# Moving the branch A norm and the branch C mixture out of the output projection and into passes that run beside the last B projections

A Trainium2 kernel in Tile, reviewed for correctness before it was run.

## The reference

~~~python
import math
import jax
import jax.numpy as jnp
from jax import lax
import numpy as np
D_MODEL = 1024
BATCH = 1
SEQ = 1024
DEPTH = 1
HEAD_DIM = 64
A_HEADS = D_MODEL // 4 // HEAD_DIM
A_QK_DIM = HEAD_DIM // 2
B_HEADS = D_MODEL // 2 // HEAD_DIM
C_HEADS = D_MODEL // 4 // HEAD_DIM
C_PAIRS = ((128, 1), (512, 4), (2048, 16))
C_GROUPS = len(C_PAIRS)
A_W = A_HEADS * HEAD_DIM
B_W = B_HEADS * HEAD_DIM
C_W = C_HEADS * HEAD_DIM
MIX_W = A_W + B_W + C_W
A_OFF = 0
B_OFF = A_OFF + 3 * A_W
F_OFF = B_OFF + 3 * B_W
C_OFF = F_OFF + B_HEADS
N_IN = C_OFF + 3 * C_GROUPS * C_W
D_FF = 4 * D_MODEL
N_BUCKETS = 32
MAX_DISTANCE = 2048
N_BIAS_HEADS = A_HEADS + C_GROUPS * C_HEADS
Q_BLOCK = 128
NORM_EPS = 1e-6
NEG_INF = -1e30
kernel_name = "hybrid_diff_fox_dilated_trunk"
def rmsnorm(x, g):
    xf = x.astype(jnp.float32)
    y = xf * lax.rsqrt(jnp.mean(xf * xf, axis=-1, keepdims=True) + NORM_EPS)
    return (y * g.astype(jnp.float32)).astype(x.dtype)
def t5_bucket(dist):
    max_exact = N_BUCKETS // 2
    d = jnp.maximum(dist, 0)
    df = jnp.maximum(d, 1).astype(jnp.float32)
    large = max_exact + (jnp.log(df / max_exact) / math.log(MAX_DISTANCE / max_exact)
                         * (N_BUCKETS - max_exact)).astype(jnp.int32)
    large = jnp.minimum(large, N_BUCKETS - 1)
    return jnp.where(d < max_exact, d, large)
def diff_attention(q, k, v, lam, lam_init, sub_g, bias_a):
    bsz, seq = q.shape[0], q.shape[1]
    scale = A_QK_DIM ** -0.5
    kpos = jnp.arange(seq)
    def block(i):
        q0 = i * Q_BLOCK
        qb = lax.dynamic_slice_in_dim(q, q0, Q_BLOCK, axis=1)
        dist = (q0 + jnp.arange(Q_BLOCK))[:, None] - kpos[None, :]
        bias = jnp.transpose(bias_a[t5_bucket(dist)], (2, 0, 1)).astype(jnp.float32)
        logits = jnp.einsum('bqhcd,bkhcd->bchqk', qb, k).astype(jnp.float32) * scale + bias
        logits = jnp.where(dist >= 0, logits, NEG_INF)
        p = jax.nn.softmax(logits, axis=-1)
        a = p[:, 0] - lam * p[:, 1]
        return jnp.einsum('bhqk,bkhd->bqhd', a.astype(v.dtype), v)
    out = lax.map(block, jnp.arange(seq // Q_BLOCK))
    out = jnp.moveaxis(out, 0, 1).reshape(bsz, seq, A_HEADS, HEAD_DIM)
    return rmsnorm(out, sub_g) * (1.0 - lam_init)
def forgetting_attention(q, k, v, f_logit):
    bsz, seq = q.shape[0], q.shape[1]
    scale = HEAD_DIM ** -0.5
    log_f = jax.nn.log_sigmoid(f_logit.astype(jnp.float32))
    cum = jnp.transpose(jnp.cumsum(log_f, axis=1), (0, 2, 1))
    kpos = jnp.arange(seq)
    def block(i):
        q0 = i * Q_BLOCK
        qb = lax.dynamic_slice_in_dim(q, q0, Q_BLOCK, axis=1)
        cq = lax.dynamic_slice_in_dim(cum, q0, Q_BLOCK, axis=2)
        causal = (q0 + jnp.arange(Q_BLOCK))[:, None] >= kpos[None, :]
        decay = cq[:, :, :, None] - cum[:, :, None, :]
        logits = jnp.einsum('bqhd,bkhd->bhqk', qb, k).astype(jnp.float32) * scale + decay
        logits = jnp.where(causal, logits, NEG_INF)
        p = jax.nn.softmax(logits, axis=-1)
        return jnp.einsum('bhqk,bkhd->bqhd', p.astype(v.dtype), v)
    out = lax.map(block, jnp.arange(seq // Q_BLOCK))
    return jnp.moveaxis(out, 0, 1).reshape(bsz, seq, B_HEADS, HEAD_DIM)
def dilated_attention(q, k, v, bias_c):
    bsz, seq = q.shape[0], q.shape[1]
    scale = HEAD_DIM ** -0.5
    qs = [q[:, :, g] for g in range(C_GROUPS)]
    ks = [k[:, :, g] for g in range(C_GROUPS)]
    vs = [v[:, :, g] for g in range(C_GROUPS)]
    def block(i):
        q0 = i * Q_BLOCK
        qpos = q0 + jnp.arange(Q_BLOCK)
        outs, lses = [], []
        for g, (window, dil) in enumerate(C_PAIRS):
            n_keys = window // dil + 1
            dist = jnp.arange(n_keys) * dil
            kidx = qpos[:, None] - dist[None, :]
            valid = kidx >= 0
            kidx = jnp.maximum(kidx, 0)
            kg = jnp.take(ks[g], kidx, axis=1)
            vg = jnp.take(vs[g], kidx, axis=1)
            qg = lax.dynamic_slice_in_dim(qs[g], q0, Q_BLOCK, axis=1)
            bias = bias_c[t5_bucket(dist), g * C_HEADS:(g + 1) * C_HEADS]
            logits = (jnp.einsum('bqhd,bqkhd->bhqk', qg, kg).astype(jnp.float32) * scale
                      + jnp.transpose(bias).astype(jnp.float32)[None, :, None, :])
            logits = jnp.where(valid[None, None], logits, NEG_INF)
            m = jnp.max(logits, axis=-1, keepdims=True)
            e = jnp.exp(logits - m)
            s = jnp.sum(e, axis=-1, keepdims=True)
            outs.append(jnp.einsum('bhqk,bqkhd->bqhd', (e / s).astype(vg.dtype), vg))
            lses.append((m + jnp.log(s))[..., 0])
        alpha = jax.nn.softmax(jnp.stack(lses, axis=0), axis=0)
        alpha = jnp.transpose(alpha, (0, 1, 3, 2))[..., None]
        return jnp.sum(alpha * jnp.stack(outs, axis=0).astype(jnp.float32), axis=0)
    out = lax.map(block, jnp.arange(seq // Q_BLOCK))
    return jnp.moveaxis(out, 0, 1).reshape(bsz, seq, C_HEADS, HEAD_DIM).astype(q.dtype)
def setup_inputs(seed: int = 0) -> dict:
    key = jax.random.key(seed)
    ks = jax.random.split(key, 16)
    L, D = DEPTH, D_MODEL
    def nrm(k, shape, s):
        return jax.random.normal(k, shape, jnp.float32) * s
    return {
        'x': nrm(ks[0], (BATCH, SEQ, D), 1.0),
        'norm1_g': 1.0 + nrm(ks[1], (L, D), 0.02),
        'w_in': nrm(ks[2], (L, D, N_IN), D ** -0.5),
        'b_f': 2.0 + nrm(ks[3], (L, B_HEADS), 0.1),
        'lam_q1': nrm(ks[4], (L, A_QK_DIM), 0.1),
        'lam_k1': nrm(ks[5], (L, A_QK_DIM), 0.1),
        'lam_q2': nrm(ks[6], (L, A_QK_DIM), 0.1),
        'lam_k2': nrm(ks[7], (L, A_QK_DIM), 0.1),
        'diff_norm_g': 1.0 + nrm(ks[8], (L, HEAD_DIM), 0.02),
        'w_o': nrm(ks[9], (L, MIX_W, D), MIX_W ** -0.5),
        'norm2_g': 1.0 + nrm(ks[10], (L, D), 0.02),
        'w_1': nrm(ks[11], (L, D, D_FF), D ** -0.5),
        'w_2': nrm(ks[12], (L, D_FF, D), D_FF ** -0.5),
        'rel_bias': nrm(ks[13], (N_BUCKETS, N_BIAS_HEADS), 0.5),
        'final_g': 1.0 + nrm(ks[14], (D,), 0.02),
    }
def reference(x, norm1_g, w_in, b_f, lam_q1, lam_k1, lam_q2, lam_k2, diff_norm_g,
              w_o, norm2_g, w_1, w_2, rel_bias, final_g):
    bsz, seq = x.shape[0], x.shape[1]
    bias_a = rel_bias[:, :A_HEADS]
    bias_c = rel_bias[:, A_HEADS:]
    for l in range(DEPTH):
        h = rmsnorm(x, norm1_g[l])
        proj = jnp.einsum('bsd,dn->bsn', h, w_in[l])
        qa = proj[..., A_OFF:A_OFF + A_W].reshape(bsz, seq, A_HEADS, 2, A_QK_DIM)
        ka = proj[..., A_OFF + A_W:A_OFF + 2 * A_W].reshape(bsz, seq, A_HEADS, 2, A_QK_DIM)
        va = proj[..., A_OFF + 2 * A_W:B_OFF].reshape(bsz, seq, A_HEADS, HEAD_DIM)
        lam_init = 0.8 - 0.6 * math.exp(-0.3 * l)
        lam = (jnp.exp(jnp.sum(lam_q1[l].astype(jnp.float32) * lam_k1[l].astype(jnp.float32)))
               - jnp.exp(jnp.sum(lam_q2[l].astype(jnp.float32) * lam_k2[l].astype(jnp.float32)))
               + lam_init)
        out_a = diff_attention(qa, ka, va, lam, lam_init, diff_norm_g[l], bias_a)
        qb = proj[..., B_OFF:B_OFF + B_W].reshape(bsz, seq, B_HEADS, HEAD_DIM)
        kb = proj[..., B_OFF + B_W:B_OFF + 2 * B_W].reshape(bsz, seq, B_HEADS, HEAD_DIM)
        vb = proj[..., B_OFF + 2 * B_W:F_OFF].reshape(bsz, seq, B_HEADS, HEAD_DIM)
        f_logit = proj[..., F_OFF:C_OFF] + b_f[l]
        out_b = forgetting_attention(qb, kb, vb, f_logit)
        qc = proj[..., C_OFF:C_OFF + C_GROUPS * C_W].reshape(bsz, seq, C_GROUPS, C_HEADS, HEAD_DIM)
        kc = proj[..., C_OFF + C_GROUPS * C_W:C_OFF + 2 * C_GROUPS * C_W].reshape(bsz, seq, C_GROUPS, C_HEADS, HEAD_DIM)
        vc = proj[..., C_OFF + 2 * C_GROUPS * C_W:N_IN].reshape(bsz, seq, C_GROUPS, C_HEADS, HEAD_DIM)
        out_c = dilated_attention(qc, kc, vc, bias_c)
        mixed = jnp.concatenate([out_a.reshape(bsz, seq, A_W).astype(x.dtype),
                                 out_b.reshape(bsz, seq, B_W).astype(x.dtype),
                                 out_c.reshape(bsz, seq, C_W).astype(x.dtype)], axis=-1)
        x = x + jnp.einsum('bsm,md->bsd', mixed, w_o[l])
        h2 = rmsnorm(x, norm2_g[l])
        u = jnp.square(jax.nn.relu(jnp.einsum('bsd,df->bsf', h2, w_1[l])))
        x = x + jnp.einsum('bsf,fd->bsd', u, w_2[l])
    return rmsnorm(x, final_g)
_drawn_inputs = setup_inputs
def setup_inputs(seed=0):
    import zlib
    import numpy as np
    out = dict(_drawn_inputs(seed))
    spreads = {}
    factors = {'norm1_g': 3.124,
     'b_f': 2.948,
     'lam_q1': 2.78,
     'lam_k1': 3.419,
     'lam_q2': 6.747,
     'lam_k2': 6.459,
     'diff_norm_g': 7.68,
     'norm2_g': 3.423,
     'final_g': 2.9}
    for name, (base, spread) in spreads.items():
        noise = np.random.default_rng([zlib.crc32(name.encode()), seed]).standard_normal(out[name].shape)
        drawn = base * np.exp(spread * noise) if base else spread * noise
        out[name] = jnp.asarray(drawn.astype(out[name].dtype))
    for name, factor in factors.items():
        out[name] = (out[name] * factor).astype(out[name].dtype)
    return out
~~~

## The kernel before

This version passed the check below.

Parts that the change does not touch are left out, as marked.

~~~python
import math
from contextlib import ExitStack
import numpy as np
import concourse.bass as bass
import concourse.tile as tile
from concourse import bass_utils, mybir
from concourse._compat import with_exitstack
F32 = mybir.dt.float32
F32R = mybir.dt.float32r
AF = mybir.ActivationFunctionType
ALU = mybir.AluOpType
PSUM = bass.MemoryType.PSUM
DRAM = bass.MemoryType.DRAM
P = 128
S = 1024
DM = 1024
DFF = 4096
NB = 8
NEG = -1e30
EPS = 1e-6
BIG = 3e38
ORDER = "C00 C01 A00 C10 A01 C11 A02 C20 A03 B02 C21 B03 B00 B01"
PACE = {"C00": 1.0, "C01": 0.78, "A00": 0.239, "C10": 0.75, "A01": 0.552, "C11": 0.829, "A02": 0.243, "C20": 1.15, "A03": 0.116, "C21": 0.224, "B02": 0.69, "B03": 0.373, "B00": 0.474, "B01": 0.917}
BUBBLE = 4.12
AHEAD = 2
BT = 3
TURNS = {"A": 30, "B": 1, "C": 1}
LAG = 2
STEP = {"s": 0.8, "t": 1.8, "o": 0.7}
A_OFF = 0
B_OFF = 768
F_OFF = 2304
C_OFF = 2312
DILS = (1, 4, 16)
VA = 1151
VC = 383
VG3 = 127
VOFF = (VA, VA + VC, VA + 2 * VC)
VL = VA + 2 * VC + VG3
# ... lines 40 to 45 left out
def _onehot():
# ... lines 47 to 58 left out
    return oh
def dap(ap, offset, dims):
    return bass.AP(tensor=ap.tensor, offset=ap.offset + offset, ap=dims)
@with_exitstack
def trunk_kernel(ctx, tc, x, norm1_g, w_in, b_f, lam_q1, lam_k1, lam_q2, lam_k2,
                 diff_norm_g, w_o, norm2_g, w_1, w_2, rel_bias, final_g, onehot, out):
    nc = tc.nc
    V, G, A, T = nc.vector, nc.gpsimd, nc.scalar, nc.tensor
# ... lines 67 to 70 left out
    def pool(name, bufs, space=None):
        kw = {} if space is None else dict(space=space)
        return ctx.enter_context(tc.tile_pool(name=name, bufs=bufs, **kw))
# ... lines 74 to 88 left out
    def htile(shape, dt, name):
        return hp.tile(shape, dt, tag="h", name=name)
    def utile(shape, dt, name):
        return up.tile(shape, dt, tag="u", name=name)
    def ptile(shape, dt, name):
        return pp.tile(shape, dt, tag="p", name=name)
    def qtile(shape, dt, name):
        return qp.tile(shape, dt, tag="q", name=name)
    def wtile(shape, dt, name):
        return wp.tile(shape, dt, tag="w", name=name)
    def rtile(shape, name):
        return rp.tile(shape, F32, tag="r", name=name)
    def vtile(shape, dt, name):
        return vp.tile(shape, dt, tag="v", name=name)
    def ttile(shape, name):
        return tp.tile(shape, F32, tag="t", name=name)
    def stile(shape, name, bufs=None):
        kw = {} if bufs is None else dict(bufs=bufs)
        return sp.tile(shape, F32, tag=name, name=name, **kw)
    state = {}
    warm = const.tile([P, 1], F32, name="warm")
    G.memset(warm, 1.0)
    A.activation(warm, warm, AF.Sqrt)
    ident = const.tile([P, P], F32, name="ident")
# ... lines 113 to 115 left out
    ident_r = const.tile([P, P], F32R, name="ident_r")
# ... lines 117 to 121 left out
    above_r = const.tile([P, P], F32R, name="above_r")
    V.tensor_copy(above_r, above)
    def newton_rsqrt(y, t, w, eng):
        eng.tensor_tensor(w, y, y, op=ALU.mult)
        eng.tensor_tensor(w, w, t, op=ALU.mult)
        eng.tensor_scalar(w, w, -0.5, 1.5, op0=ALU.mult, op1=ALU.add)
        eng.tensor_tensor(y, y, w, op=ALU.mult)
    def row_rstd(src, junk):
        ss = stile([P, 1], "ss", 3)
        A.activation(junk, src, AF.Square, accum_out=ss)
        return rstd(ss)
    def rstd(ss):
        t = stile([P, 1], "nt", 3)
        V.tensor_scalar(t, ss, 1.0 / DM, EPS, op0=ALU.mult, op1=ALU.add)
        y = stile([P, 1], "ny", 3)
        w = stile([P, 1], "nw", 3)
        A.activation(w, t, AF.Sqrt)
        V.reciprocal(y, w)
        newton_rsqrt(y, t, w, V)
        return y
    def bcast_row(vec, n, name):
        t = ttile([P, n], name)
        dma(t, dap(vec, 0, [[0, P], [1, n]]))
        return t
    def norm_transpose(sb, src, g_bc, dst, name):
        xh = ptile([P, DM], F32, name)
        y = row_rstd(src, xh)
        V.scalar_tensor_tensor(xh, src, y, g_bc, op0=ALU.mult, op1=ALU.mult)
        half, c0 = sb // 4, (sb % 4) * P
        for q in range(2):
            pt = ps_t.tile([P, 512], F32, tag="t", name="pt")
# ... lines 153 to 161 left out
    def split_tiles(name):
        return [[[htile([P, 2, 512], F32R, f"{name}{l}{h}{k}") for k in range(4)]
                 for h in range(2)] for l in range(2)]
    hT = split_tiles("hT")
    rep = [None] * 4
    def bias_vectors():
        rb = const.tile([33, 16], F32, name="rb")
        G.memset(rb[32:33, :], NEG)
        dma(rb[0:32, :], rel_bias)
        vec_d = dp.tile([16, VL], F32, name="vec_d")
        for c in range(2):
# ... lines 173 to 176 left out
            for c2 in range(0, n, 512):
                n2 = min(512, n - c2)
                pv = ps_o.tile([P, 512], F32, tag="o", name="pv")
                T.matmul(pv[:16, :n2], rb, oh[:, c2:c2 + n2], start=True, stop=True)
                V.tensor_copy(vs[:, c2:c2 + n2], pv[:16, :n2])
            dma(vec_d[:, 1024 * c:1024 * c + n], vs[:, :n])
        yield
        for r in (1, 0, 2, 3):
            off, n, r0, rows = ((0, VA, 0, P), (VOFF[0], VC, 4, P), (VOFF[1], VC, 8, P),
                                (VOFF[2], VG3, 12, 64))[r]
            t = dp.tile([rows, 4, n], F32, name=f"rep{r0}")
            dma(t[:, :, :], dap(vec_d[:, :], r0 * VL + off, [[0, rows], [VL, 4], [1, n]]))
            rep[r] = t
            yield
    def toeplitz(dst, r, h, n, rows, width):
        a = rep[r][:, :, :]
        dma(dst, dap(a, h * n + rows - 1, [[4 * n - 1, rows], [1, width]]))
    lam_init = 0.8 - 0.6 * math.exp(-0.3 * 0)
    dg2 = const.tile([P, 1], F32, name="dg2")
    nlam = const.tile([P, 1], F32, name="nlam")
    bf_bc = const.tile([P, 8], F32, name="bf_bc")
    def small_operands():
        lams = ttile([P, 6, 32], "lams")
        for i, v in enumerate((lam_q1, lam_k1, lam_q2, lam_k2)):
            dma(lams[:, i, :], dap(v, 0, [[0, P], [1, 32]]))
        for hh in range(2):
            dma(dg2[hh * 64:(hh + 1) * 64, :], dap(diff_norm_g, 0, [[1, 64], [1, 1]]))
        dma(bf_bc, dap(b_f, 0, [[0, P], [1, 8]]))
        V.tensor_scalar(dg2, dg2, 1.0 - lam_init, None, op0=ALU.mult)
        ldot = const.tile([P, 2], F32, name="ldot")
        for i in range(2):
            V.tensor_tensor_reduce(out=lams[:, 4 + i, :], in0=lams[:, 2 * i, :], in1=lams[:, 2 * i + 1, :],
                                   scale=1.0, scalar=0.0, op0=ALU.mult, op1=ALU.add,
                                   accum_out=ldot[:, i:i + 1])
        lexp = const.tile([P, 2], F32, name="lexp")
        A.activation(lexp, ldot, AF.Exp)
        V.tensor_tensor(nlam, lexp[:, 0:1], lexp[:, 1:2], op=ALU.subtract)
        V.tensor_scalar(nlam, nlam, lam_init, -1.0, op0=ALU.add, op1=ALU.mult)
    mix_d = dp.tile([768, S], F32, name="mix_d")
    def load_split(src_rows, shape, name, alloc=wtile):
        raw = rtile(shape, "raw")
        dma(raw, src_rows)
        wh = alloc(shape, F32R, name + "h")
        wl = alloc(shape, F32R, name + "l")
        A.activation(wh, raw, AF.Copy)
        G.tensor_tensor(wl, raw, wh.bitcast(F32), op=ALU.subtract)
        return wh, wl
    def proj_T(cols, between=None):
        ws = [load_split(w_in[:, c0:c0 + P].rearrange("(k p) n -> p k n", p=P), [P, 8, P], "wq")
              for c0, _ in cols]
        for half in range(2):
            for (wh, wl), (_, evac) in zip(ws, cols):
                ps = ps_d.tile([P, 512], F32, tag="d", name="psd")
                for k in range(8):
                    hh = hT[0][half][k // 2][:, k % 2, :]
                    hl = hT[1][half][k // 2][:, k % 2, :]
                    T.matmul(ps, wh[:, k, :], hh, start=(k == 0), stop=False)
                    T.matmul(ps, wh[:, k, :], hl, start=False, stop=False)
                    T.matmul(ps, wl[:, k, :], hh, start=False, stop=(k == 7))
                    if k == 7:
                        evac(ps, half)
                    yield 0.65
            if half == 0 and between is not None:
                between()
    def v_weights(c0, nv, alloc=wtile):
        return [load_split(w_in[kh * 512:(kh + 1) * 512, c0:c0 + nv].rearrange("(k p) n -> p k n", p=P),
                           [P, 4, nv], "wv", alloc) for kh in range(2)]
    def v_block(ws, vt, sb, nf=0, f_out=None, box={}):
# ... lines 245 to 247 left out
        if sb % 4 == 0:
            for p in range(2):
                vt[p].append(vtile([P, 4, 256], F32R, "vt"))
        if sb % per == 0:
            box["ps"] = ps_d.tile([P, 512], F32, tag="d", name="psd")
# ... lines 253 to 263 left out
        if sb % per == per - 1:
# ... lines 265 to 272 left out
            if nf:
                V.tensor_tensor(f_out[:, sb, :], ps[:, 256:264], bf_bc, op=ALU.add)
        yield 0.65
    def proj_v(c0, nf=0, f_out=None):
        ws = v_weights(c0, 256 + nf)
        vt, box = [[], []], {}
        for sb in range(NB):
            yield from v_block(ws, vt, sb, nf, f_out, box)
        return vt
    def proj_A(c0, scale, dst):
        hi = utile([P, S], F32R, "ahi")
        lo = utile([P, S], F32R, "alo")
        def evac(ps, half):
            cs = slice(half * 512, (half + 1) * 512)
            A.activation(hi[:, cs], ps, AF.Copy, scale=scale)
            V.scalar_tensor_tensor(lo[:, cs], ps, scale, hi[:, cs].bitcast(F32),
                                   op0=ALU.mult, op1=ALU.subtract)
        yield from proj_T([(c0, evac)])
        dma(dst[:, 0, :], hi.bitcast(F32))
        dma(dst[:, 1, :], lo.bitcast(F32))
    def stack_A(src, u, keys):
        st = utile([P, S], F32R, "sa")
        base = 64 * u * S
        for r in range(2):
            dims = [[2 * S, 32], [0, 2], [1, S]] if keys else [[S, 64], [1, S]]
            dma(st[64 * r:64 * r + 64, :].bitcast(F32), dap(src, base + (r * S if keys else 0), dims))
        return st
    def permuted(ps_rows, dst_rows, half, dil):
# ... lines 301 to 306 left out
    def stack_q(dil):
        qs = [utile([P, S], F32R, "qs") for _ in range(2)]
        def evac(ps, half):
            for hh in range(2):
                own, oth = slice(hh * 64, hh * 64 + 64), slice(64 - hh * 64, 128 - hh * 64)
                i, o = permuted(ps[own, :], qs[hh][own, :], half, dil)
                A.activation(o, i, AF.Copy, scale=0.125)
                i, o2 = permuted(ps[own, :], qs[hh][oth, :], half, dil)
                V.scalar_tensor_tensor(o2, i, 0.125, o.bitcast(F32), op0=ALU.mult, op1=ALU.subtract)
        return qs, evac
    def stack_k(dil):
        kh, kl = [], []
        for hh in range(2):
            kh.append(utile([P, S], F32R, "kh"))
            kl.append(utile([P, S], F32R, "kl"))
            G.memset(kl[hh][64 - hh * 64:128 - hh * 64, :].bitcast(F32), 0.0)
        def evac(ps, half):
            for hh in range(2):
                own = slice(hh * 64, hh * 64 + 64)
                i, o = permuted(ps[own, :], kh[hh][own, :], half, dil)
                A.activation(o, i, AF.Copy)
                i, o2 = permuted(ps[own, :], kl[hh][own, :], half, dil)
                V.tensor_tensor(o2, i, o.bitcast(F32), op=ALU.subtract)
        return kh, kl, evac
    def project_qk(cq, ck, dil, between=None):
        qs, evac_q = stack_q(dil)
        if between is None:
            yield from proj_T([(cq, evac_q)])
        kh, kl, evac_k = stack_k(dil)
        if between is None:
            yield from proj_T([(ck, evac_k)])
        else:
            yield from proj_T([(cq, evac_q), (ck, evac_k)], between)
        for hh, t in enumerate(kh):
            own, oth = slice(hh * 64, hh * 64 + 64), slice(64 - hh * 64, 128 - hh * 64)
# ... lines 342 to 345 left out
    def transposed(blocks):
        n = P * len(blocks)
        pt = ps_t.tile([P, 512], F32, tag="t", name="pt")
# ... lines 349 to 357 left out
    def out_sum(po, n, dst, view=lambda a: a):
        u = stile([64, 256], "u", 2)
        A.activation(u[:, :n], po[64:128, :n], AF.Copy)
        V.tensor_tensor(dst, view(po[0:64, :n]), view(u[:, :n]), op=ALU.add)
    def pv_block(po, cols, vt, kb, h, pT, c0, n, first, last):
        lhs = vt[kb // 4][:, kb % 4, h * P:(h + 1) * P]
        for part in range(2):
            T.matmul(po[:, cols:cols + n], lhs, pT[part][:, c0:c0 + n],
                     start=(first and part == 0), stop=(last and part == 1))
    def causal_pv(ip, rows, vt, h, dst):
        po = ps_o.tile([P, 512], F32, tag="o", name="po")
# ... lines 369 to 388 left out
    def softmax_row(pt, mats, table, wq, acc, total, mask=False):
        for ch in range((wq + 511) // 512):
            n = min(512, wq - 512 * ch)
            s = ps_s.tile([P, 512], F32, tag="s", name="s")
# ... lines 393 to 406 left out
    def store_rows(st, n, dsts):
        pst = ps_t.tile([P, 512], F32, tag="t", name="pt")
# ... lines 409 to 414 left out
    sa_d = dp.tile([4, S], F32, name="sa_d")
    aqk_d = dp.tile([2, 2, P, 2, S], F32, name="aqk_d")
# ... lines 417 to 423 left out
    def table_A(h):
        t = tables["A", 0, h] = ttile([P, S], "tab")
        toeplitz(t, 0, h, VA, P, S)
    def attend_A(h, qk, vt):
        qs, ks = qk
        p, hh = h // 2, h % 2
        box = {}
        def before(ip):
# ... lines 432 to 454 left out
            return rows
        def after(ip, rows):
            orow = box["oa"][hh * 64:(hh + 1) * 64, :]
            yield from causal_pv(ip, rows, vt[p], hh, orow[:, ip * 256:(ip + 1) * 256])
# ... lines 459 to 465 left out
    oc_d = dp.tile([3, 2, P, S], F32, name="oc_d")
    st_d = dp.tile([3, 2, 4, S], F32, name="st_d")
    co_d = dp.tile([3, 4, S], F32, name="co_d")
# ... lines 469 to 471 left out
    def store_vC(g, vn, half):
        for p in range(2):
            if half == 0:
                vc_d[g, p] = dp.tile([S, 256], F32, name=f"v_d{g}{p}")
# ... lines 476 to 508 left out
    def attend_C(g, p, qk, vt):
# ... lines 510 to 527 left out
        def before(hh, ip):
            if hh == 0 and ip == 0:
                setup()
            if g < 2:
                pt = qtile([P, 2, 256], F32, "prow")
                s = ps_s.tile([P, 512], F32, tag="s", name="s")
# ... lines 534 to 542 left out
            else:
                pt = qtile([P, 4, P], F32, "prow")
                s = ps_s.tile([P, 512], F32, tag="s", name="s")
# ... lines 546 to 551 left out
        def after(hh, ip, pt):
            orow = box["oc"][hh * 64:(hh + 1) * 64, :]
            if g < 2:
# ... lines 555 to 561 left out
                po = ps_o.tile([P, 512], F32, tag="o", name="po")
# ... lines 563 to 571 left out
            else:
                pT = transposed([pt[:, j, :] for j in range(4)])
                yield "t"
                po = ps_o.tile([P, 512], F32, tag="o", name="po")
# ... lines 576 to 593 left out
    def coefs_C():
# ... lines 595 to 598 left out
        for g in range(3):
            for t, tile_ in ((0, cm), (1, cs)):
# ... lines 601 to 607 left out
                for h in range(4):
                    dma(d[8 * h:8 * h + 8, :].rearrange("p (r j) -> p r j", r=dl),
                        dap(st_d[g, t, h:h + 1, :], 0, [[nj, 8], [S // dl, dl], [1, nj]]))
                nat[t][g] = d.rearrange("p (r j) -> p j r", r=dl)
        def view(g, a):
# ... lines 613 to 616 left out
        for g in range(3):
            e = ce[:, g, :]
            V.tensor_tensor(view(g, e), nat[0][g], view(g, nmin), op=ALU.subtract)
            A.activation(e, e, AF.Exp, scale=-1.0)
            if g == 0:
                V.tensor_tensor(view(g, tot), view(g, e), nat[1][g], op=ALU.mult)
            else:
                V.tensor_tensor(view(g, tmp), view(g, e), nat[1][g], op=ALU.mult)
                V.tensor_tensor(tot, tot, tmp, op=ALU.add)
        V.reciprocal(tmp, tot)
        for g in range(3):
            V.tensor_tensor(ce[:, g, :], ce[:, g, :], tmp, op=ALU.mult)
            dma(co_d[g].rearrange("h (q n) -> (h q) n", n=P), ce[:, g, :])
    rb_d = dp.tile([8, S], F32, name="rb_d")
    ncum_d = dp.tile([8, S], F32, name="ncum_d")
    def decay_B(fl):
        f = fl.rearrange("p b h -> p (b h)")
        lx = qtile([P, 512], F32, "lx")
        t = [lx[:, 64 * i:64 * (i + 1)] for i in range(4)]
        V.scalar_tensor_tensor(t[0], f, -1.0, f, op0=ALU.mult, op1=ALU.max)
        A.activation(t[0], t[0], AF.Exp, scale=-1.0)
        V.tensor_scalar(t[1], t[0], 1.0, None, op0=ALU.add)
        V.tensor_scalar(t[2], t[1], -1.0, None, op0=ALU.add)
        V.tensor_tensor(t[2], t[0], t[2], op=ALU.subtract)
        V.reciprocal(t[3], t[1])
        V.tensor_tensor(t[2], t[2], t[3], op=ALU.mult)
        A.activation(t[1], t[1], AF.Ln)
        V.tensor_tensor(t[1], t[1], t[2], op=ALU.add)
        V.scalar_tensor_tensor(t[0], f, 0.0, t[1], op0=ALU.min, op1=ALU.subtract)
        lf = t[0].rearrange("p (b h) -> p b h", h=8)
        pre = t[3].rearrange("p (b h) -> p b h", h=8)
        V.memset(pre[:, 0, :], 0.0)
        for b in range(1, NB):
            V.tensor_tensor(pre[:, b, :], pre[:, b - 1, :], lf[:, b - 1, :], op=ALU.add)
        tri = lx[:, 256:512].rearrange("p (t q) -> p t q", t=2)
        G.memset(tri, 1.0)
        G.affine_select(out=tri[:, 0, :], in_=tri[:, 0, :], pattern=[[1, P]], compare_op=ALU.is_ge,
                        fill=0.0, base=0, channel_multiplier=-1)
        pc = ps_o.tile([P, 512], F32, tag="o", name="po")
        T.matmul(pc[:, :64], tri[:, 0, :], t[0], start=True, stop=False)
        T.matmul(pc[:, :64], tri[:, 1, :], t[3], start=False, stop=True)
        V.tensor_copy(t[1], pc[:, :64])
        pt = ps_t.tile([P, 512], F32, tag="t", name="pt")
        T.transpose(pt[:64, :P], t[1], ident)
        nr = qtile([64, P], F32, "nr")
        A.activation(nr, pt[:64, :P], AF.Copy, scale=-1.0)
        dma(dap(ncum_d[:, :], 0, [[P, NB], [S, 8], [1, P]]), nr)
    def project_B(p, between=None):
        return project_qk(B_OFF + p * P, B_OFF + 512 + p * P, 1, between)
    def table_B(h):
        t = tables["B", h] = ttile([P, S], "nck")
        dma(t, dap(ncum_d[:, :], h * S, [[0, P], [1, S]]))
    def decay_table(h, ip):
        nck = tables["B", h]
        wd, c0 = (2 * ip + 2) * P, 2 * ip * P
        dec = ttile([P, S], "dec")
        ref = stile([P, 1], "ref", 3)
        V.tensor_scalar(ref, nck[:, c0:c0 + 1], -1.0, None, op0=ALU.mult)
        G.tensor_scalar(dec[:, :wd], nck[:, :wd], ref, 1.0, op0=ALU.add, op1=ALU.mult)
        return dec
    def attend_B(p, qk, vt):
        qs, kh, kl = qk
        box = {}
        def before(hh, ip):
            h = 2 * p + hh
            if ip == 0:
                if hh == 0:
                    box["ob"] = ttile([P, S], "ob")
                    box["st"] = stile([P, 2, NB], "stb", 2)
                    box["dec"] = decay_table(h, 0)
            rows = []
            dec = box["dec"]
            if (hh, ip) == (0, 2):
                table_B(h + 1)
            for qi in (2 * ip, 2 * ip + 1):
                wq = (qi + 1) * P
                acc = stile([P, 2], "accb", 6)
                pt = prow(wq)
                yield from softmax_row(pt, qk_mats(qs, kh, kl, hh, slice(qi * P, (qi + 1) * P)),
                                       dec, wq, acc, box["st"][:, hh, qi:qi + 1], mask=True)
                rows.append(pt)
                if qi % 2 == 0 and (hh, ip) != (1, 3):
                    box["dec"] = decay_table(h + ip // 3, (ip + 1) % 4)
            return rows
        def after(hh, ip, rows):
            h, ob = 2 * p + hh, box["ob"]
            orow = ob[hh * 64:(hh + 1) * 64, :]
            yield from causal_pv(ip, rows, vt[p % 2], hh, orow[:, ip * 256:(ip + 1) * 256])
            if ip == 3:
                dma(mix_d[256 + h * 64:256 + (h + 1) * 64, :], orow)
            if ip == 3 and hh == 1:
                st = box["st"].rearrange("p h b -> p (h b)")
                V.reciprocal(st, st)
                store_rows(st, 16, [rb_d[2 * p:2 * p + 2].rearrange("h (b q) -> (h b) q", q=P)])
        for hh in range(2):
            for ip in range(4):
                yield ((lambda hh=hh, ip=ip: before(hh, ip)),
                       (lambda rows, hh=hh, ip=ip: after(hh, ip, rows)))
    def bcast_heads(src, first, cs):
        t = htile([P, 2, 512], F32, "hb")
        for hh in range(2):
            dma(t[hh * 64:(hh + 1) * 64], dap(src, (first + hh) * S + cs.start,
                                              [[0, 64], [2 * S, 2], [1, 512]]))
        return t
    def raw_mixed(src, cs, name):
        t = htile([P, 2, 512], F32, name)
        dma(t, src[:, cs].rearrange("(m p) s -> p m s", p=P))
        return t
    def mixed_A(cs):
        o = raw_mixed(mix_d[0:256], cs, "oa")
        t = bcast_heads(sa_d[:, :], 0, cs)
        w = htile([P, 2, 512], F32, "naw")
        yield
        G.tensor_tensor(w, o, o, op=ALU.mult)
        yield
        for m in range(2):
            pm = ps_d.tile([P, 512], F32, tag="d", name="psd")
            T.matmul(pm, state["half_ones"], w[:, m, :], start=True, stop=True)
            V.tensor_tensor(t[:, m, :], t[:, m, :], pm, op=ALU.add)
        y = htile([P, 2, 512], F32, "nay")
        A.activation(y, t, AF.Ln)
        A.activation(y, y, AF.Exp, scale=-0.5)
        yield
        newton_rsqrt(y, t, w, V)
        V.scalar_tensor_tensor(o, o, dg2, y, op0=ALU.mult, op1=ALU.mult)
        return o
    def mixed_B(mp, cs):
        o = raw_mixed(mix_d[256 * mp:256 * (mp + 1)], cs, "ob")
        r = bcast_heads(rb_d[:, :], 4 * (mp - 1), cs)
        yield
        G.tensor_tensor(o, o, r, op=ALU.mult)
        return o
    def mixed_C(cs):
        os_, cb = [], []
        for g in range(3):
            os_.append(htile([P, 2, 512], F32, "oc"))
            dma(os_[g], oc_d[g][:, :, cs].rearrange("m p s -> p m s"))
            cb.append(bcast_heads(co_d[g], 0, cs))
        yield
        for g, (o, c) in enumerate(zip(os_, cb)):
            for m in range(2):
                V.tensor_tensor(o[:, m, :], o[:, m, :], c[:, m, :], op=ALU.mult)
                if g:
                    V.tensor_tensor(os_[0][:, m, :], os_[0][:, m, :], o[:, m, :], op=ALU.add)
        return os_[0]
    def mixed(mp, half):
        cs = slice(half * 512, (half + 1) * 512)
        o = yield from mixed_A(cs) if mp == 0 else mixed_C(cs) if mp == 3 else mixed_B(mp, cs)
        yield
        hi = htile([P, 2, 512], F32R, "mxh")
        lo = htile([P, 2, 512], F32R, "mxl")
        A.activation(hi, o, AF.Copy)
        V.tensor_tensor(lo, o, hi.bitcast(F32), op=ALU.subtract)
        return hi, lo
    def wo_tiles(mp, alloc):
        return [load_split(w_o[m * P:(m + 1) * P, :], [P, DM], "wo", alloc)
                for m in (2 * mp, 2 * mp + 1)]
    x1, xa = [], []
    def out_proj(sb, mx, wo, src, dst):
        s0 = (sb % 4) * P
        for dh in range(2):
            cs = slice(dh * 512, (dh + 1) * 512)
            ps = ps_d.tile([P, 512], F32, tag="d", name="psd")
            for i, (wh, wl) in enumerate(wo):
                hi, lo = mx[0][:, i, s0:s0 + P], mx[1][:, i, s0:s0 + P]
                T.matmul(ps, hi, wh[:, cs], start=(i == 0), stop=False)
                T.matmul(ps, hi, wl[:, cs], start=False, stop=False)
                T.matmul(ps, lo, wh[:, cs], start=False, stop=(i == 1))
                if i == 0:
                    yield 0.65
            V.tensor_tensor(dst[:, cs], src[:, cs], ps, op=ALU.add)
            yield 0.65
    mx, staged = {}, {}
    def advance(mp, half):
        gen = staged.setdefault((mp, half), mixed(mp, half))
        try:
            next(gen)
        except StopIteration as e:
            mx[mp, half] = e.value
    def first_part():
        advance(3, 0)
    def out_proj_parts():
        needs = {0: [u for u in sched if u[0] == "A"] + [sched[-2]],
                 2: [("B", 0, 2), ("B", 0, 3)], 1: sched}
        parts = (3, 0, 2, 1)
        steps = {(3, 1): [(3, 1)], (0, 0): [(0, 1)], (0, 1): [(0, 1)], (0, 2): [(0, 1)], (0, 3): [(0, 1)]}
        steps.update({(3, sb): [(0, 0)] for sb in range(2, 7)})
        steps[3, 7] = [(0, 1)]
        for mp, nxt, sb in ((0, 2, 4), (2, 1, AHEAD)):
            later = max(sb + 1, 4)
            for half, first in ((0, sb), (1, later)):
                for k in range(3):
                    steps.setdefault((mp, first + k), []).append((nxt, half))
        advance(3, 0)
        advance(3, 1)
        wo = wo_tiles(3, wtile)
        yield BUBBLE / 2
        advance(3, 0)
        advance(3, 1)
        for sb in range(NB):
            x1.append(htile([P, DM], F32, "x1"))
            dma(x1[sb], x[sb * P:(sb + 1) * P, :])
        yield BUBBLE / 2
        for i, mp in enumerate(parts[:3]):
            nxt = parts[i + 1]
            for sb in range(NB):
                for q, half in steps.get((mp, sb), ()):
                    if (q, half) not in staged and half == 0:
                        while not done.issuperset(needs[q]):
                            yield None
                        if q == 0:
                            h1 = state["half_ones"] = const.tile([P, P], F32, name="half_ones")
                            G.memset(h1, 0.0)
                            for hh in range(2):
                                G.memset(h1[hh * 64:(hh + 1) * 64, hh * 64:(hh + 1) * 64], 1.0 / 64)
                        wo_next = wo_tiles(q, wtile if q == 2 else utile)
                    advance(q, half)
                yield from out_proj(sb, mx[mp, sb // 4], wo, x1[sb], x1[sb])
            wo = wo_next
        state["last"] = [mx[1, 0], mx[1, 1]], wo
    sched = [(k[0], int(k[1]), int(k[2])) for k in ORDER.split()]
    done = set()
    def startup():
        xt, ws = [], []
        def load_x(n):
            for _ in range(n):
                t = utile([P, DM], F32, "xt")
                dma(t, x[len(xt) * P:(len(xt) + 1) * P, :])
                xt.append(t)
        load_x(2)
        g1_bc = bcast_row(norm1_g, DM, "g1_bc")
        ws.append(v_weights(C_OFF + 1536, 256))
        load_x(4)
        ws.append(v_weights(C_OFF + 1536 + 256, 256, utile))
        vt, boxes = [[[], []] for _ in range(2)], [{}, {}]
        bias = bias_vectors()
        for sb in range(NB):
            if sb >= len(xt):
                load_x(1)
            norm_transpose(sb, xt[sb], g1_bc, hT, "xh")
            if 1 < sb < 7:
                next(bias)
            for g in range(2):
                for _ in v_block(ws[g], vt[g], sb, box=boxes[g]):
                    pass
            if sb % 4 == 3:
                store_vC(1, vt[1], sb // 4)
        small_operands()
        return vt[0]
    def prepare(u):
        kind, g, p = u
        if kind == "A":
            if p == 0:
                state["va"] = yield from proj_v(A_OFF + 512)
                yield from project_A(0)
            qk = stacks_A(p)
            if p == 1:
                yield from project_A(1)
            return qk, state["va"]
        if kind == "C":
            if (g, p) == (0, 0):
                state["vc"] = startup()
            if (g, p) == (2, 0):
                yield from values_C(2)
            qk = yield from project_C(g, p)
            return qk, (state["vc"][p] if g == 0 else reload_C(g, p))
        if p % 2 == 0:
            fl = stile([P, NB, 8], "fl", 1) if p else None
            state["B", p // 2] = yield from proj_v(B_OFF + 1024 + 256 * (p // 2), 8 if p else 0, fl)
            if p:
                state["fl"] = fl
        qk = yield from project_B(p, first_part if u == sched[-1] else None)
        if p == 0:
            while not done.issuperset(u for u in sched if u[0] == "C"):
                yield None
            coefs_C()
        return qk, state["B", p // 2]
    def table(u):
        kind, g, p = u
        if kind == "A":
            table_A(p)
        elif kind == "B":
            table_B(2 * p)
        else:
            table_C(g, p)
    def tasks():
        for i, (kind, g, p) in enumerate(sched):
            while len(ready) <= i:
                next(dense)
            if kind == "A":
                gen = attend_A(p, *ready[i])
            elif kind == "B":
                gen = attend_B(p, *ready[i])
            else:
                gen = attend_C(g, p, *ready[i])
            stages = list(gen)
            if i == 0:
                table(sched[0])
            for j, (before, after) in enumerate(stages):
                if j == len(stages) - 1 and i + 1 < len(sched) and sched[i + 1] == ("B", 0, 2):
                    while "fl" not in state:
                        next(dense)
                    decay_B(state["fl"])
                if j == len(stages) - 1 and i + 1 < len(sched):
                    table(sched[i + 1])
                yield kind, PACE[kind + str(g) + str(p)], before, after
                if j == 0 and i:
                    done.add(sched[i - 1])
    ready = []
    due = [0.0]
    def dense_stream():
        for u in sched:
            ready.append((yield from prepare(u)))
        yield from out_proj_parts()
    def step(gen, w):
        try:
            kind = next(gen)
        except StopIteration as e:
            return True, e.value
        due[0] += w * STEP[kind]
        while due[0] > 0:
            d = next(dense, None)
            if d is None:
                due[0] = 0.0
            else:
                due[0] -= d
        return False, None
    def paced(first, second):
        runs = [r for r in (first, second) if r is not None]
        val = None
        while runs:
            for r in list(runs):
                gen, w, n = r
                for _ in range(n):
                    end, v = step(gen, w)
                    if end:
                        runs.remove(r)
                        if r is first:
                            val = v
                        break
        return val
    dense = dense_stream()
    late = None
    for kind, w, before, after in tasks():
        val = paced((before(), w, TURNS[kind]), late)
        late = (after(val), w, 1)
    paced(None, late)
    done.update(sched)
    for _ in dense:
        pass
    h2 = [[None, None], [None, None]]
    last, wo = state["last"]
    g2_bc = bcast_row(norm2_g, DM, "g2_bc")
    for sb in range(NB):
        half = sb // 4
        xa.append(vtile([P, DM], F32, "xa") if sb < 6 else ttile([P, DM], "xa"))
        for _ in out_proj(sb, last[half], wo, x1[sb], xa[sb]):
            pass
        if sb % 4 == 3:
            for l in range(2):
                h2[l][half] = [htile([P, 2, 512], F32R, f"h2{l}{half}{k}") for k in range(4)]
            for b in range(sb - 3, sb + 1):
                norm_transpose(b, xa[b], g2_bc, h2, "xh")
    NF = 4
    NCH = DFF // (NF * P)
    gf_bc = bcast_row(final_g, DM, "gf_bc")
    banks = [(ps_d, "d", "psd"), (ps_s, "s", "s"), (ps_t, "t", "pt"), (ps_d, "d", "psd"),
             (ps_s, "s", "s"), (ps_t, "t", "pt"), (ps_t, "t", "pt"), (ps_o, "o", "po")]
    turn = [0]
    def bank():
        p, tag, name = banks[turn[0] % len(banks)]
        turn[0] += 1
        return p.tile([P, 512], F32, tag=tag, name=name)
    for c in range(NCH):
        us = []
        def hidden(ws, u3, half):
            (wh, wl), (uh, ul, tmp) = ws, u3
            cs = slice(half * 512, (half + 1) * 512)
            ps = bank()
            for k in range(8):
# ... lines 997 to 1001 left out
            A.activation(tmp[:, cs], ps, AF.Relu)
            V.scalar_tensor_tensor(tmp[:, cs], ps, 0.0, tmp[:, cs], op0=ALU.max, op1=ALU.mult)
            A.activation(uh[:, cs], tmp[:, cs], AF.Copy)
            V.tensor_tensor(ul[:, cs], tmp[:, cs], uh[:, cs].bitcast(F32), op=ALU.subtract)
        for f0 in range(0, NF, 2):
            ws, u3 = [], []
            for ft in range(c * NF + f0, c * NF + f0 + 2):
                ws.append(load_split(w_1[:, ft * P:(ft + 1) * P].rearrange("(k p) n -> p k n", p=P),
                                     [P, 8, P], "w1"))
                u3.append((utile([P, S], F32R, "uh"), utile([P, S], F32R, "ul"),
                           utile([P, S], F32, "ut")))
            for i, half in ((0, 0), (1, 0), (0, 1), (1, 1)) if c == 0 else ((0, 0), (0, 1), (1, 0), (1, 1)):
# ... lines 1014 to 1053 left out
_INS = ['x', 'norm1_g', 'w_in', 'b_f', 'lam_q1', 'lam_k1', 'lam_q2', 'lam_k2', 'diff_norm_g',
        'w_o', 'norm2_g', 'w_1', 'w_2', 'rel_bias', 'final_g']
_OUTS = [((1, 1024, 1024), 'float32')]
def kernel(**inputs):
# ... lines 1058 to 1064 left out
    for name in _INS + ['onehot']:
        a = _onehot() if name == 'onehot' else _np.ascontiguousarray(inputs[name])
        arrays[f"in_{name}_dram"] = a
        args.append(nc.dram_tensor(f"in_{name}_dram", a.shape, _mybir.dt.from_np(a.dtype), kind="ExternalInput").ap())
    for i, (shape, dtype) in enumerate(_OUTS):
        dt = _mybir.dt.from_np(_np.dtype(dtype))
        args.append(nc.dram_tensor(f"out_{i}_dram", shape, dt, kind="ExternalOutput").ap())
# ... lines 1072 to 1077 left out
~~~

## The change

The change takes the per-head norm of branch A and the weighted sum of branch C's three groups out of the staging of the output projection. Two generators, `finish_A` and `finish_C`, load 512-column row blocks, finish them on the Vector and Scalar engines and write finished rows to a `mix_d` widened to 1024 rows. `beside` interleaves them with the B03 and B01 query and key projections, where those engines have room. The staging of parts 0 and 3 then shrinks to one load and a hi/lo split, with fewer `h` tiles and a shorter step table.

~~~diff
--- before.py
+++ after.py
@@ -211,9 +211,9 @@
         lexp = const.tile([P, 2], F32, name="lexp")
         A.activation(lexp, ldot, AF.Exp)
         V.tensor_tensor(nlam, lexp[:, 0:1], lexp[:, 1:2], op=ALU.subtract)
         V.tensor_scalar(nlam, nlam, lam_init, -1.0, op0=ALU.add, op1=ALU.mult)
-    mix_d = dp.tile([768, S], F32, name="mix_d")
+    mix_d = dp.tile([DM, S], F32, name="mix_d")
     def load_split(src_rows, shape, name, alloc=wtile):
         raw = rtile(shape, "raw")
         dma(raw, src_rows)
         wh = alloc(shape, F32R, name + "h")
@@ -721,48 +721,77 @@
     def raw_mixed(src, cs, name):
         t = htile([P, 2, 512], F32, name)
         dma(t, src[:, cs].rearrange("(m p) s -> p m s", p=P))
         return t
-    def mixed_A(cs):
-        o = raw_mixed(mix_d[0:256], cs, "oa")
-        t = bcast_heads(sa_d[:, :], 0, cs)
-        w = htile([P, 2, 512], F32, "naw")
-        yield
-        G.tensor_tensor(w, o, o, op=ALU.mult)
-        yield
-        for m in range(2):
-            pm = ps_d.tile([P, 512], F32, tag="d", name="psd")
-            T.matmul(pm, state["half_ones"], w[:, m, :], start=True, stop=True)
-            V.tensor_tensor(t[:, m, :], t[:, m, :], pm, op=ALU.add)
-        y = htile([P, 2, 512], F32, "nay")
-        A.activation(y, t, AF.Ln)
-        A.activation(y, y, AF.Exp, scale=-0.5)
-        yield
-        newton_rsqrt(y, t, w, V)
-        V.scalar_tensor_tensor(o, o, dg2, y, op0=ALU.mult, op1=ALU.mult)
-        return o
+    def with_rows(o_src, c_src, first, cs):
+        t = rtile([P, 2, 512], "fin")
+        dma(t[:, 0, :], o_src[:, cs])
+        for hh in range(2):
+            dma(t[hh * 64:(hh + 1) * 64, 1, :], dap(c_src, (first + hh) * S + cs.start, [[0, 64], [1, 512]]))
+        return t
+    def finish_A():
+        half_ones = const.tile([P, P], F32, name="half_ones")
+        G.memset(half_ones, 0.0)
+        for hh in range(2):
+            G.memset(half_ones[hh * 64:(hh + 1) * 64, hh * 64:(hh + 1) * 64], 1.0 / 64)
+        for p in range(2):
+            for half in range(2):
+                cs = slice(half * 512, (half + 1) * 512)
+                rows = mix_d[p * P:(p + 1) * P]
+                t = with_rows(rows, sa_d[:, :], 2 * p, cs)
+                o, e = t[:, 0, :], t[:, 1, :]
+                yield
+                wy = wtile([P, 2, 512], F32, "nwy")
+                w, y = wy[:, 0, :], wy[:, 1, :]
+                A.activation(w, o, AF.Square)
+                pm = ps_d.tile([P, 512], F32, tag="d", name="psd")
+                T.matmul(pm, half_ones, w, start=True, stop=True)
+                V.tensor_tensor(e, e, pm, op=ALU.add)
+                A.activation(y, e, AF.Ln)
+                A.activation(y, y, AF.Exp, scale=-0.5)
+                yield
+                newton_rsqrt(y, e, w, V)
+                V.scalar_tensor_tensor(o, o, dg2, y, op0=ALU.mult, op1=ALU.mult)
+                dma(rows[:, cs], o)
+    def finish_C():
+        for p in range(2):
+            acc = wtile([P, S], F32, "fac")
+            for half in range(2):
+                cs = slice(half * 512, (half + 1) * 512)
+                for g in range(3):
+                    t = with_rows(oc_d[g, p], co_d[g], 2 * p, cs)
+                    yield
+                    if g == 0:
+                        V.tensor_tensor(acc[:, cs], t[:, 0, :], t[:, 1, :], op=ALU.mult)
+                    else:
+                        V.tensor_tensor(t[:, 0, :], t[:, 0, :], t[:, 1, :], op=ALU.mult)
+                        V.tensor_tensor(acc[:, cs], acc[:, cs], t[:, 0, :], op=ALU.add)
+            dma(mix_d[768 + p * P:768 + (p + 1) * P], acc)
+    def beside(main, side, every):
+        n = 0
+        while True:
+            try:
+                d = next(main)
+            except StopIteration as e:
+                for _ in side:
+                    pass
+                return e.value
+            yield d
+            n += 1
+            if n % every == 0:
+                next(side, None)
     def mixed_B(mp, cs):
         o = raw_mixed(mix_d[256 * mp:256 * (mp + 1)], cs, "ob")
         r = bcast_heads(rb_d[:, :], 4 * (mp - 1), cs)
         yield
         G.tensor_tensor(o, o, r, op=ALU.mult)
         return o
-    def mixed_C(cs):
-        os_, cb = [], []
-        for g in range(3):
-            os_.append(htile([P, 2, 512], F32, "oc"))
-            dma(os_[g], oc_d[g][:, :, cs].rearrange("m p s -> p m s"))
-            cb.append(bcast_heads(co_d[g], 0, cs))
-        yield
-        for g, (o, c) in enumerate(zip(os_, cb)):
-            for m in range(2):
-                V.tensor_tensor(o[:, m, :], o[:, m, :], c[:, m, :], op=ALU.mult)
-                if g:
-                    V.tensor_tensor(os_[0][:, m, :], os_[0][:, m, :], o[:, m, :], op=ALU.add)
-        return os_[0]
     def mixed(mp, half):
         cs = slice(half * 512, (half + 1) * 512)
-        o = yield from mixed_A(cs) if mp == 0 else mixed_C(cs) if mp == 3 else mixed_B(mp, cs)
+        if mp in (1, 2):
+            o = yield from mixed_B(mp, cs)
+        else:
+            o = raw_mixed(mix_d[256 * mp:256 * (mp + 1)], cs, "om")
         yield
         hi = htile([P, 2, 512], F32R, "mxh")
         lo = htile([P, 2, 512], F32R, "mxl")
         A.activation(hi, o, AF.Copy)
@@ -798,11 +827,9 @@
     def out_proj_parts():
         needs = {0: [u for u in sched if u[0] == "A"] + [sched[-2]],
                  2: [("B", 0, 2), ("B", 0, 3)], 1: sched}
         parts = (3, 0, 2, 1)
-        steps = {(3, 1): [(3, 1)], (0, 0): [(0, 1)], (0, 1): [(0, 1)], (0, 2): [(0, 1)], (0, 3): [(0, 1)]}
-        steps.update({(3, sb): [(0, 0)] for sb in range(2, 7)})
-        steps[3, 7] = [(0, 1)]
+        steps = {(3, 3): [(0, 0)], (3, 5): [(0, 0)], (3, 6): [(0, 1)], (0, 1): [(0, 1)]}
         for mp, nxt, sb in ((0, 2, 4), (2, 1, AHEAD)):
             later = max(sb + 1, 4)
             for half, first in ((0, sb), (1, later)):
                 for k in range(3):
@@ -810,9 +837,8 @@
         advance(3, 0)
         advance(3, 1)
         wo = wo_tiles(3, wtile)
         yield BUBBLE / 2
-        advance(3, 0)
         advance(3, 1)
         for sb in range(NB):
             x1.append(htile([P, DM], F32, "x1"))
             dma(x1[sb], x[sb * P:(sb + 1) * P, :])
@@ -823,13 +849,8 @@
                 for q, half in steps.get((mp, sb), ()):
                     if (q, half) not in staged and half == 0:
                         while not done.issuperset(needs[q]):
                             yield None
-                        if q == 0:
-                            h1 = state["half_ones"] = const.tile([P, P], F32, name="half_ones")
-                            G.memset(h1, 0.0)
-                            for hh in range(2):
-                                G.memset(h1[hh * 64:(hh + 1) * 64, hh * 64:(hh + 1) * 64], 1.0 / 64)
                         wo_next = wo_tiles(q, wtile if q == 2 else utile)
                     advance(q, half)
                 yield from out_proj(sb, mx[mp, sb // 4], wo, x1[sb], x1[sb])
             wo = wo_next
@@ -884,9 +905,16 @@
             fl = stile([P, NB, 8], "fl", 1) if p else None
             state["B", p // 2] = yield from proj_v(B_OFF + 1024 + 256 * (p // 2), 8 if p else 0, fl)
             if p:
                 state["fl"] = fl
-        qk = yield from project_B(p, first_part if u == sched[-1] else None)
+        gen = project_B(p, first_part if u == sched[-1] else None)
+        if u == ("B", 0, 3):
+            while not done.issuperset(v for v in sched if v[0] == "A"):
+                yield None
+            gen = beside(gen, finish_A(), 3)
+        elif u == sched[-1]:
+            gen = beside(gen, finish_C(), 2)
+        qk = yield from gen
         if p == 0:
             while not done.issuperset(u for u in sched if u[0] == "C"):
                 yield None
             coefs_C()
~~~

## The check

The check is the build for the chip, then a run in the instruction-level simulator with its race detector on. The run must end, and the outputs must be finite and agree with the reference within bounds. The ways it can end:

A. it passes
B. a data race: two accesses to the same memory (SBUF, PSUM or DRAM) that nothing orders, a PSUM bank conflict among them
C. a semaphore race: a wait that different increments can meet, or an increment or clear that is not ordered with a wait and can change what the wait sees
D. deadlock or hang: instructions wait on each other for ever, whether the build finds the cycle, the simulator stops, or the run times out
E. NaN or inf turns up in an output or on the way
F. wrong values: finite, but they differ from the reference by more than the check allows
G. a read of memory that was never written or still holds another tile's data, or an access out of bounds
H. the build refuses the kernel: no space, an operand or instruction that the hardware rules do not allow, or a check of the builder such as low-precision accumulation
I. the chip stops the program with an error

## The review, before the run

The riskiest buffer is the DRAM tile `mix_d`, which now carries data between generators that advance at different rates. Tile orders accesses by the order in which they are traced, so each read must be traced after its write.

**mix_d rows 768 to 1023 (branch C).** `finish_C` writes them with `dma(mix_d[768 + p * P:768 + (p + 1) * P], acc)`, once per `p`, after both halves and all three groups. There is one `yield` per (p, half, g), so 12 in all. The write for p=0 is traced in the 7th `next` and the write for p=1 in the 13th.

The reader is `mixed(3, 0)`, whose first step is now `o = raw_mixed(mix_d[256 * mp:256 * (mp + 1)], cs, "om")`. It covers all of rows 768 to 1023, columns 0 to 511. That first step is still started by `first_part`, which `proj_T` calls at `if half == 0 and between is not None: between()`.

The counts for B01 are these:
- `proj_T` with two columns yields 2 x 8 = 16 times in half 0, and nothing in `project_qk` yields before that.
- `beside(gen, finish_C(), 2)` has therefore called `next(side)` 8 times when the 17th `next(main)` runs `between()`.
- Eight steps cover all of p=0, but for p=1 only the g=0 product of half 0 and the load of g=1.

Rows 896 to 1023 have no write at that point. Theirs comes at n=26, ten projection steps later. Tile sees a read followed by a write and makes the write wait for the read, so this is ordered and is not a race. The load takes never-written DRAM, which the simulator fills with NaN.

In the earlier version `first_part` loaded only `oc_d` and `co_d`, both complete by then. The call stayed, but its source is now produced by the generator running beside it. NaN in `o[:, 1, :]` goes into `hi` and `lo`, through the `out_proj` matmuls and into `x1[0..3]`. Nothing reloads (3, 0): the next `advance(3, 0)` only splits. This is the place that deserves the least trust.

**mix_d for (3, 1).** It is loaded in `out_proj_parts`, after `prepare` of B01 has returned. `beside` drains its side generator before returning, so this load is safe.

**mix_d rows 0 to 255 (branch A).** `finish_A` has 8 yields and needs 9 steps. B03's projection has 32 yields at `every` = 3, giving 10 steps, and the rest would be drained anyway. The first reader is at step (3, 3), much later. The in-place read and rewrite touches the same block and is tracked. Safe.

**Waiting on done.** A03 enters `done` after the first stage of B02, and B03's preparation is needed only at task 11. The `yield None` loop therefore ends. `fl` comes from B02's preparation, before this wait.

**oc_d and co_d.** B00's `prepare` waits for every C unit and calls `coefs_C()` before B01's `prepare` begins. Safe.

**Slots.** `acc` and `nwy` share tag `w` with the weights. If four slots are held by B01's weights, `acc` waits for their release, but no projection matmul needs `acc`, so there is no cycle. `fin` is 4 KiB, the same as a `raw` tile. Demand on `h` falls. The pool sizes are not shown, so a little doubt stays.

**PSUM.** `pm` is a separate `d` tile, and one matmul starts and stops it. It does not share a group with the open projection.

**Layouts and numerics.** `with_rows` places head 2p+hh on partitions 64hh upward, matching the row order of `mix_d`. `AF.Square` replaces a self product, and the Ln/Exp seed with its Newton step is unchanged.

**Step table.** Parts 0 and 3 need two advances per half. They get (3,3) and (3,5), then (3,6) and (0,1). Part 3 gets `first_part` plus one for half 0, and two for half 1. All are in time.

The fault is a premature read. Its visible form should be non-finite values, although a report naming the unwritten read itself is close behind.

A 0.05, B 0.03, C 0.01, D 0.03, E 0.49, F 0.03, G 0.33, H 0.02, I 0.01

Forecast: E

## The result

The version produced NaN or inf.

~~~text
NonfiniteError: mix_d_135 has 65536 nan elements, 50%
~~~

## The repair

A later version passed the same check. Against the failing version:

~~~diff
--- before.py
+++ after.py
@@ -906,19 +906,19 @@
             state["B", p // 2] = yield from proj_v(B_OFF + 1024 + 256 * (p // 2), 8 if p else 0, fl)
             if p:
                 state["fl"] = fl
         gen = project_B(p, first_part if u == sched[-1] else None)
         if u == ("B", 0, 3):
             while not done.issuperset(v for v in sched if v[0] == "A"):
                 yield None
             gen = beside(gen, finish_A(), 3)
         elif u == sched[-1]:
-            gen = beside(gen, finish_C(), 2)
+            gen = beside(gen, finish_C(), 1)
         qk = yield from gen
         if p == 0:
             while not done.issuperset(u for u in sched if u[0] == "C"):
                 yield None
             coefs_C()
         return qk, state["B", p // 2]
     def table(u):
         kind, g, p = u
         if kind == "A":
~~~

## Why

**The fault.** `mixed(3, 0)` loads the finished branch C rows before `finish_C` has traced the write of half of them. The lines involved are:
- `gen = beside(gen, finish_C(), 2)`
- the unchanged call `if half == 0 and between is not None: between()`
- the new load `o = raw_mixed(mix_d[256 * mp:256 * (mp + 1)], cs, "om")`, which `between` reaches through `first_part` and `advance(3, 0)`

**How far the projection is.** For B01, `project_qk` calls `proj_T` with two columns. Half 0 yields 2 x 8 = 16 times, and `between()` runs inside the 17th `next(main)`. With `every` = 2, `beside` has advanced its side generator 16 / 2 = 8 times by then.

**How far `finish_C` is.** It yields once per (p, half, g), 12 times in all. Six of them belong to p = 0, so the 7th advance traces the p = 0 write and starts p = 1. The 8th advance does only the g = 0 product of half 0 and the g = 1 load. The p = 1 write, `dma(mix_d[768 + p * P:768 + (p + 1) * P], acc)`, needs the 13th advance, at 26 projection yields.

**The load and the message.** The load covers rows 768 to 1023 and columns 0 to 511, which is 256 x 512 = 131072 elements. Rows 768 to 895 have a traced write, so the load waits for it. Rows 896 to 1023 have none, so nothing makes the load wait, and the later write is ordered after the load. Those rows were never written, and the simulator fills such memory with NaN. That gives 128 x 512 = 65536 elements, half of the view, as in "mix_d_135 has 65536 nan elements, 50%". The percentage fits the loaded view; against the whole 1024 x 1024 tile it would be 6.25%.

**Why this is new.** Before the change, the first step of part 3 read `oc_d` and `co_d`, which were complete before B01's preparation began. The change moved that step onto data produced beside the same projection, and left the call where it was.

**The repair.** Only the 2 became a 1 in the `finish_C` line. The side generator now advances after every projection yield, so 16 advances precede the 17th `next(main)`. The 13th traces the p = 1 write and ends the generator. The load then follows both writes in trace order, and Tile makes it wait for both. This removes the early read and does not merely quiet the check. The later version passed.

The cure rests on a count, 13 against 16, a margin of three. No line enforces it: more yields in `finish_C` or fewer in half 0 could bring the fault back. Draining the side generator before `between()` would tie the order to the code (not run). The cost of the denser interleaving is not settled.

The `finish_A` line, its `every` of 3 and the step table stay as they were. The message prints the tile and the counts, not the rows or the instruction. That the read is the `mixed(3, 0)` load follows from the counts above. The other 256-row reads of `mix_d` each come after their writer by a drained generator or a wait on `done`.

## On a chip

Yes. By the order in the code, the load would fetch whatever bytes DRAM held in rows 896 to 1023, so the second pair of branch C heads would enter the output projection as stale or arbitrary data for the first 512 positions. Nothing orders the load after the write, so no hang is implied and the likely harm is silently wrong output; this rests on the code, and no run on a chip is shown.

## The review in hindsight

The review found the fault and forecast the letter that came. The deciding step was the count at the unchanged callback: "`beside(gen, finish_C(), 2)` has therefore called `next(side)` 8 times when the 17th `next(main)` runs `between()`", set against the 13th advance that the second write needs. It also named the rows, 896 to 1023, and the printed 65536 and 50% match them over the 256 x 512 load.

It rightly excluded a race: the late write is still ordered after the read, so only the contents are wrong.

One part was true of the code but not needed. The review followed the NaN through `hi`, `lo` and `out_proj` into `x1`, while the message names `mix_d` itself. The check therefore objected to the loaded source, and none of that later path was needed to get this letter.

## What to carry to other kernels

When a producer becomes a generator run beside other work, list every callback that fires inside that work and ask what it now reads. Count the producer's advances up to the callback against the advances its last needed write takes; here that was 8 against 13, and 16 against 13 after the repair. Tile orders accesses as they are traced, so a load traced too early is cleanly ordered and still reads what the memory held before the write, here bytes nobody had written. A drain at the end protects only readers that come after the drain.
